# A change to a kernel

A Trainium2 kernel in raw Bass. Each change is traced through the code before it is run; then its result is given, and at the end why.

## The inputs

From the reference program:

~~~python
D_MODEL = 2048
BATCH = 1
SEQ = 256
DEPTH = 1
D_MIX = D_MODEL
D_POOL = D_MIX // 2
POOL_WINDOWS = (2, 4, 8, 16)
N_POOL_GROUPS = len(POOL_WINDOWS)
POOL_GROUP = D_POOL // N_POOL_GROUPS
D_ATTN = D_MIX - D_POOL
HEAD_DIM = 128
N_HEADS = D_ATTN // HEAD_DIM
IDX_HEADS = 16
IDX_DIM = 64
TOPK_MAX = 256
Q_BLOCK = 128
D_FF = 5632
CONV_WIDTH = 3
EPS = 1e-6
D_IN = D_POOL + 3 * D_ATTN + IDX_HEADS * IDX_DIM + IDX_DIM + IDX_HEADS
MOBA_HEADS = 8
MOBA_HEAD_DIM = 128
MOBA_WIDTH = MOBA_HEADS * MOBA_HEAD_DIM
MOBA_BLOCK = 256
MOBA_TOPK = 3
MOBA_Q_CHUNK = 64
PARTIAL_ROPE_DIM = MOBA_HEAD_DIM // 4
MLA_HEADS = 8
MLA_NOPE_DIM = 128
MLA_ROPE_DIM = 64
MLA_V_DIM = 128
MLA_Q_RANK = 512
MLA_KV_RANK = 256
MLA_WIDTH = MLA_HEADS * MLA_V_DIM
MLA_Q_BLOCK = 128
ROPE_THETA = 500000.0
D_FF_2 = -(-8 * D_MODEL // (3 * 256)) * 256
N_BRANCHES = 2
IN_SIZES = (MOBA_WIDTH, MOBA_WIDTH, MOBA_WIDTH, MLA_Q_RANK, MLA_KV_RANK, MLA_ROPE_DIM, N_BRANCHES * D_MODEL)
def setup_inputs(seed=0):
    out = dict(first_inputs(seed))
    for name, value in second_inputs(seed + 1).items():
        if name != "x":
            out[name + "_2"] = value
    return out
def setup_inputs(seed=0):
    import zlib
    import numpy as np
    out = dict(_drawn_inputs(seed))
    spreads = {}
    factors = {'pool_scale': 4.567,
     'q_norm_g': 8.0,
     'k_norm_g': 8.0,
     'ffn_norm_g': 3.956,
     'conv_b': 7.842,
     'attn_norm_2': 8.0,
     'q_norm_2': 8.0,
     'kv_norm_2': 8.0,
     'ffn_norm_2': 4.745,
     'final_norm_2': 2.813}
    for name, (base, spread) in spreads.items():
        noise = np.random.default_rng([zlib.crc32(name.encode()), seed]).standard_normal(out[name].shape)
        drawn = base * np.exp(spread * noise) if base else spread * noise
        out[name] = jnp.asarray(drawn.astype(out[name].dtype))
    for name, factor in factors.items():
        out[name] = (out[name] * factor).astype(out[name].dtype)
    return out
~~~

## The kernel

This version passes the check below. Parts that the changes do not touch are left out, as marked.

~~~python
import concourse.bass as bass
from concourse import mybir
from contextlib import ExitStack
import math
import numpy as np
F32 = mybir.dt.float32
F32R = mybir.dt.float32r
I32 = mybir.dt.int32
ALU = mybir.AluOpType
ACT = mybir.ActivationFunctionType
AX = mybir.AxisListType
P = 128
S = 256
NT = S // P
D = 2048
KT = D // P
CW = 512
KC = 2
KC_KW = 8
RING = 4
LEAD = 3
DFF = 5632
FT = DFF // P
PAIRS = DFF // CW
HD = 128
NH = 8
TOPK = 64
IDX_HEADS, IDX_DIM = 16, 64
KW = IDX_DIM + IDX_HEADS
WINDOWS = (2, 4, 8, 16)
ROPE_A, ROPE_B = 32, 64
EPS = 1e-6
FMIN = -3.4028234663852886e38
ROPE_THETA = 500000.0
ROUND = 1.5 * 2.0 ** 23
# ... lines 36 to 42 stand in the diff
CT = 2 * DFF // P
def rel_unit(u):
    return (0, 8 * u, 8, P) if u < 2 else (1, 4 * (u - 2), 4, S)
def plan():
    groups, first, at = [], [], {}
    def group(*g):
        first.append(first[-1] + len(groups[-1][3]) if groups else 0)
        groups.append(g)
        return first[-1] + len(g[3])
    def put(n, *step):
        at.setdefault(n, []).append(step)
    whole = list(range(KT // KC))
    def copy_out(n, kind, *dest):
        put(n, "evac", kind, len(groups) - 1, *dest)
        if kind == "stage" and dest[0] in ("q1", "k1"):
            put(n + 1, "headsq", dest[0], len(groups) - 1)
            put(n + 3, "headscale", dest[0], len(groups) - 1)
            put(n + 4, "turn_copy", dest[0], len(groups) - 1)
            put(n + 5, "copy2", *dest)
        elif kind == "stage" and dest[0] in ("qa", "ka"):
            put(n + 1, "rope", "a", len(groups) - 1)
            put(n + 4, "turn_copy", dest[0], len(groups) - 1)
            put(n + 5, "copy2", *dest)
        elif kind == "stage" and dest[0] == "qr":
            put(n + 1, "rope", "b", len(groups) - 1)
            put(n + 4, "turn_copy", dest[0], len(groups) - 1)
            put(n + 5, "copy2", *dest)
        elif kind == "stage":
            put(n + 1, "turn_copy", dest[0], len(groups) - 1)
            put(n + 2, "copy2", *dest)
# ... lines 73 to 81 left out
    def residual(n, g, b, gain):
# ... lines 83 to 86 left out
            put(b + 2, "split_x", n, gain, 0)
            put(b + 3, "split_x", n, gain, 1)
        else:
# ... lines 90 to 114 stand in the diff
                attend(b + 2 - 4 * half, "one", 2 * half); attend(b + 10 - 4 * half, "one", 2 * half + 1)
    for n in range(2):
        b = group("w_in", CW * n, CW, whole, "x")
        put(b, "evac", "stage", len(groups) - 1)
# ... lines 119 to 141 left out
    for name, col in (("qa", 0), ("ka", 1024), ("va", 2048)):
# ... lines 143 to 148 left out
    for name, col in (("qa", 0), ("ka", 1024), ("va", 2048)):
# ... lines 150 to 181 left out
        self.now, self.i, self.per = 0, None, 0
# ... lines 183 to 189 left out
def two_layer_kernel(nc, a, out):
    groups, first, at, up1, up2, n_end = plan()
# ... lines 192 to 196 left out
    with ctx:
        def sb(name, shape, dt=F32, c=ctx):
            return c.enter_context(nc.sbuf_tensor(name, shape, dt))
        def sem(name):
            return ctx.enter_context(nc.semaphore(name))
# ... lines 202 to 204 left out
        xT_hi, xT_lo = xT[:, :, 0], xT[:, :, 1]
        w_raw = sb("w_raw", [P, RING, KC, CW])
        w_hi, w_lo = sb("w_hi", [P, RING, KC, CW], F32R), sb("w_lo", [P, RING, KC, CW], F32R)
        stage = sb("stage", [P, 2, NT, CW])
# ... lines 209 to 212 left out
        cols = sb("cols", [P, G_ROWS + 4 * CT])
# ... lines 214 to 219 left out
        lsum, lmean = sb("lsum", [P, 2, NT]), sb("lmean", [P, 2, NT])
        lrstd = sb("lrstd", [P, 2, NT])
        negmax, psum_, pinv = sb("negmax", [P, 4]), sb("p_sum", [P, 4]), sb("p_inv", [P, 4])
# ... lines 223 to 228 stand in the diff
                v1 = sb("v1", [P, NT, NH * HD], F32, q)
                with ExitStack() as s:
                    qiT = sb("qiT", [P, IDX_HEADS // 2, S], F32, s)
# ... lines 232 to 235 left out
                isc = sb("isc", [P, KEYS], F32, q)
# ... lines 237 to 258 left out
                vb = sb("vb", [P, 2, NT, 2 * HD], F32, q)
                krT = sb("krT", [P, 2, S], F32, q)
                rtmp = sb("rtmp", [P, 2, CW], F32, q)
# ... lines 262 to 268 stand in the diff
        rel = half_a.rearrange("p a b -> p (a b)")
        last = stage[:].rearrange("p g t c -> p g (t c)")
        spare = w_raw[:].rearrange("p r k n -> p r (k n)")
        fgain = halves[:].rearrange("p s a b -> p (s a b)")
        acc = [[ctx.enter_context(nc.psum_tensor(f"acc{g}{t}", [P, CW], F32)) for t in range(NT)] for g in range(2)]
        T = [ctx.enter_context(nc.psum_tensor(f"bank{b}", [P, CW], F32)) for b in range(4)]
# ... lines 275 to 286 stand in the diff
        consts_set, squared, mean_ready, rstd_ready = sem("consts_set"), sem("squared"), sem("mean_ready"), sem("rstd_ready")
        split_full, split_hi, split_lo = sem("split_full"), sem("split_hi"), sem("split_lo")
        copy_full, copy_done = sem("copy_full"), sem("copy_done")
        heads_mean, heads_rstd, heads_scaled, roped = sem("heads_mean"), sem("heads_rstd"), sem("heads_scaled"), sem("roped")
        rel_full, rel_done, isc_added = sem("rel_full"), sem("rel_done"), sem("isc_added")
        scores_full, scores_masked, exp_done, p_ready = sem("scores_full"), sem("scores_masked"), sem("exp_done"), sem("p_ready")
        lat_mean, lat_rstd = sem("lat_mean"), sem("lat_rstd")
        gates_open, mixed, kr_zeroed = sem("gates_open"), sem("mixed"), sem("kr_zeroed")
        spread_full, spread_done, lows_out, joined = sem("spread_full"), sem("spread_done"), sem("lows_out"), sem("joined")
        conv_seeded, conv_done, silu_done = sem("conv_seeded"), sem("conv_done"), sem("silu_done")
        up_banks = [[*acc[par], *((T[2], T[3]) if par == G_UP1 % 2 else (T[0], T[1]))] for par in range(2)]
        hidden, hidden_hi, f_ready = sem("hidden"), sem("hidden_hi"), sem("f_ready")
        dve_step, pool_step, normalised = sem("dve_step"), sem("pool_step"), sem("normalised")
        normalised_act = sem("normalised_act")
        first_tile_done, last_added, last_squared, last_rstd, before_ready, root_ready = (sem(n) for n in (
# ... lines 302 to 326 left out
                c.now, c.i, c.per = start[k] + per[k] * (PAIRS - 1), None, 0
        @block.sync
# ... lines 329 to 337 stand in the diff
                sp.dma_start(w_raw[:, 0, 1], v[:, 1]).then_inc(w_loaded[0], 16)
                chunk.now += 1
            def load(name, col, width, c):
                if chunk.now >= RING:
                    sp.wait_ge(w_split_lo, chunk.value(1 - RING))
                slot = chunk.now % RING
                views = weight_view(name, col, width, c)
                for k, v in enumerate(views):
# ... lines 346 to 352 left out
                    sp.dma_start(d, v).then_inc(w_loaded[slot], 16)
# ... lines 354 to 359 left out
            while g < len(groups):
# ... lines 361 to 363 left out
                elif g == G_UP2:
                    with_loop(sp, {"chunk": chunk}, lambda j: pair(j, "w_gate_2", 0, "w_up_2", 0), {"chunk": 16})
                    g += 2 * PAIRS
# ... lines 367 to 377 stand in the diff
                            load(name, col, width, c)
                        if name == "w_down_2" and col == 0 and c == 16:
                            sp.dma_start(fgain, a["final_norm_2"].rearrange("(a n) -> a n", a=1).to_broadcast([P, D]))\
                              .then_inc(fgain_loaded, 16)
                    g += 1
            def store(t, lo_, hi_):
                sp.dma_start(out[0, t * P:(t + 1) * P, lo_:hi_], x[:, t, lo_:hi_]).then_inc(stored, 16)
            sp.wait_ge(normalised, 1)
            store(0, 0, 2 * CW)
            sp.wait_ge(normalised, 2)
            sp.wait_ge(normalised_act, 1)
            store(0, 2 * CW, D)
            sp.wait_ge(normalised, 3)
            store(1, 0, 2 * CW)
            sp.wait_ge(normalised, 4)
            store(1, 3 * CW, D)
# ... lines 394 to 403 stand in the diff
            pool.dma_start(pos_i[:], a["positions_2"][0, :].rearrange("(t p) -> p t", p=P),
                           allow_slow_non_contiguous=True).then_inc(const_loaded, 16)
            n_rstd, n_heads, n_roped, n_lat, steps = [0], [0], [0], [0], [0]
            def step(ins):
# ... lines 408 to 418 left out
            def on_rstd():
# ... lines 420 to 426 left out
            def on_rope(kind, g):
                pool.wait_ge(acc_taken[g % 2], 2 * (g // 2 + 1))
                pool.wait_ge(tables, 2)
                for t in range(NT):
# ... lines 431 to 444 left out
                    if steps[0]:
                        pool.wait_ge(pool_step, steps[0])
# ... lines 447 to 450 left out
                    pool.wait_ge(pool_step, steps[0])
# ... lines 452 to 461 left out
                pool.wait_ge(pool_step, steps[0])
                pool.sem_inc(roped, 1)
            mine = {"headsq": on_heads, "rstd": on_rstd, "rstd0": on_rstd, "lat_rstd": on_lat, "rope": on_rope}
            for n in range(n_end + 8):
                for step_, *args in at.get(n, []):
                    if step_ == "isc" and args[0] == 5:
                        pool.wait_ge(rel_full, 6)
                        pool.dma_start(pool_w[:], a["pool_w"].rearrange("w (k p) d -> p w k d", p=P)).then_inc(pool_loaded, 16)
# ... lines 470 to 476 left out
                pool.tensor_tensor(last_r[:, t:t + 1], sumsq[:, t, 3:4], minus_half[:, 0:1], ALU.pow).then_inc(last_rstd, 1)
        @block.tensor
# ... lines 479 to 491 stand in the diff
                slot = chunk.now % RING
                for t in range(NT):
                    o = acc[g][t][:, 0:width]
# ... lines 495 to 499 left out
            def last_columns(t, c, par, ends):
                slot = (chunk.now + c) % RING
                kt = (FT // KC - RING + c) * KC
                for k in range(KC):
                    h, l = f_hi[:, kt + k, t * P:(t + 1) * P], f_lo[:, kt + k, t * P:(t + 1) * P]
                    pe.matmul(acc[par][t][:], h, w_hi[:, slot, k], start=False, stop=False)
# ... lines 506 to 525 stand in the diff
                hi, lo = in_slot(w_hi, slot, KW), in_slot(w_lo, slot, KW)
                for k in range(KC_KW):
                    kt = c * KC_KW + k
                    h, l, o = hi[:, k * KW:(k + 1) * KW], lo[:, k * KW:(k + 1) * KW], acc[g][0][0:KW, 0:S]
# ... lines 530 to 533 left out
            def stationary(kind, kt):
# ... lines 535 to 544 left out
                if kind == "cq":
                    return cqT[:, 0, kt], cqT[:, 1, kt]
                return ckvT[:, 0, kt], ckvT[:, 1, kt]
            def stream(g, width, ks, kind, need=None, steps=None, table=True):
                if g is None or g >= 2:
# ... lines 550 to 560 stand in the diff
                        last = columns(c, k, width, stationary(kind, kc * KC + k),
                                       c == 0 and k == 0, c == len(ks) - 1 and k == KC - 1, group.now % 2)
                    if kind == "kw":
                        last = kw_columns(c, group.now % 2)
# ... lines 565 to 570 left out
                if g == len(groups) - 1:
                    for c in range(RING):
                        pe.wait_ge(w_split_lo, chunk.value(c + 1))
                        last = last_columns(0, c, group.now % 2, c == RING - 1)
                    last.then_inc(first_tile_done, 1)
                    for c in range(RING):
# ... lines 577 to 589 stand in the diff
                for t in range(NT):
                    last = turn(0, t * KW, stage[0:KW, g % 2, 0, t * P:(t + 1) * P], KW)
                last.then_inc(kw_turned, 1)
                free[0] = (kw_scaled, NT)
            def turn_ki():
                wait_bank(0)
                turn(0, 0, kdup[:, 0])
                turn(0, P, kdup[:, 1]).then_inc(copy_full, 1)
                copies.now += 1
                free[0] = (copy_done, copies.now)
            def four(bank, pick, done, n):
                for cc in range(2):
                    for t in range(NT):
                        last = turn(bank, cc * S + t * P, pick(cc, t))
                last.then_inc(done, 1)
            def turn_copy(name, g):
                if name in ("q1", "k1"):
                    scaled_n[0] += 1
                    pe.wait_ge(heads_scaled, scaled_n[0])
                elif name in ("qa", "ka", "qr"):
                    roped_n[0] += 1
                    pe.wait_ge(roped, roped_n[0])
# ... lines 612 to 618 left out
            def on_rel(u):
# ... lines 620 to 638 left out
            def on_scores(which, pair):
                wait_bank(2, 3)
                pe.wait_ge(copy_done, copies.now)
                for blk in range(2):
                    nk = P * (blk + 1)
                    for j in range(2):
                        q, k, _ = operands(which, pair, j)
# ... lines 646 to 731 left out
            def on_turn_kr():
                wait_bank(0)
                roped_n[0] += 1
                pe.wait_ge(roped, roped_n[0])
                turn(0, 0, krd[:, 0])
                turn(0, P, krd[:, 1]).then_inc(copy_full, 1)
                copies.now += 1
                free[0] = (copy_done, copies.now)
            def on_turn_kn(k, g):
                wait_bank(0)
                pe.wait_ge(acc_taken[g % 2], 2 * (g // 2 + 1))
# ... lines 743 to 749 stand in the diff
            def run(n):
                for step_, *args in at.get(n, []):
                    if step_ in mine:
                        mine[step_](*args)
            def warm(count):
# ... lines 755 to 776 stand in the diff
                taken_before(par)
                pe.wait_ge(split_lo, splits.value())
                for b in range(2):
                    four(b, lambda cc, t: stage[:, 0, t, (2 * b + cc) * P:(2 * b + cc + 1) * P], split_full, 1)
                splits.now += 2
            def up_turned(par, need, table):
                pe.wait_ge(acc_taken[par], 2 * group.turns(2))
                for c in range(KT // KC):
                    if need and c in need:
                        pe.wait_ge(*need[c])
                    pe.wait_ge(w_split_lo, chunk.value(1))
                    slot = chunk.now % RING
                    for whole in ((True, False) if c % 2 == 0 else (False, True)):
                        for k in range(KC):
                            kt = c * KC + k
# ... lines 792 to 816 left out
            def feed_forward(need):
# ... lines 818 to 824 left out
                counts = {"chunk": chunk, "group": group, "splits": splits}
                with_loop(pe, counts, pair, {"chunk": 16, "group": 2, "splits": 2})
                return {1: lambda: turn_product(1 - par)}
            g, steps = 0, None
# ... lines 829 to 839 stand in the diff
                    need = {c: (f_ready, c // 2 + 1) for c in range(0, FT // KC, 2)}
                elif name == "w_down_2" and col == 0:
                    need = {c: (split_lo, now - 2 * (PAIRS - 1) + c + 1) for c in range(FT // KC)}
                elif name == "w_uq_2" and col == 0:
                    need = {0: (split_lo, lats[0])}
                elif name == "w_ukv_2" and col == 0:
                    need = {0: (split_lo, lats[1])}
                elif name == "w_branch_a_2" and col == 0:
                    need = {0: (split_lo, now)}
# ... lines 849 to 851 left out
                elif g == G_UP2:
                    steps = feed_forward(need)
                    g += 2 * PAIRS
                else:
                    stream(g, width, ks, kind, need, steps)
                    steps = None
# ... lines 858 to 861 left out
        def _(act):
            chunk, loads = Count(), [Count() for _ in range(RING)]
            splits, copies, joins, convs, hiddens = Count(), Count(), Count(), Count(), Count()
            n_rstd, n_squared, n_att, n_rel = [0], [0], [0], [0]
            def split(name, width):
                slot = chunk.now % RING
                loads[slot].now += 2 if name == "w_uq_2" else 1
                act.wait_ge(w_loaded[slot], loads[slot].sixteens())
                if chunk.per or chunk.now >= RING:
                    act.wait_ge(w_used, chunk.value(1 - RING))
                act.activation(in_slot(w_hi, slot, width), in_slot(w_raw, slot, width), ACT.Copy).then_inc(w_split_hi, 1)
                chunk.now += 1
# ... lines 874 to 877 left out
            def on_evac(kind, g, *dest):
                finished(g)
                name, _, width, _, _ = groups[g]
# ... lines 881 to 883 left out
                for t in range(NT):
                    scale = rstd[:, t:t + 1]
                    if name in ("w_uq_2", "w_ukv_2"):
                        k = 0 if name == "w_uq_2" else 1
                        scale = lrstd[:, k, t:t + 1]
# ... lines 889 to 914 left out
            def on_copy2(name, half):
                act.wait_ge(gqk_ready, 1)
                for b in range(2):
                    dest, k = {"qi": (qiT, 4), "q1": (q1T, 4), "k1": (k1T, 4), "qa": (qaT, 0), "ka": (kaT, 0),
                               "qn": (qnT, 4), "qr": (qrT, 0)}[name]
                    scale = {"k1": gqk[:], "qa": HD ** -0.5, "qn": (HD + ROPE_B) ** -0.5, "qr": (HD + ROPE_B) ** -0.5}.get(name, 1.0)
# ... lines 921 to 952 left out
            def high(outs, bank, gain=None):
                splits.now += 1
                act.wait_ge(split_full, splits.now)
                n = len(outs)
                for k, o in enumerate(outs):
                    w = CW // n
                    scale = 1.0 if gain is None else cols[:, gain + k:gain + k + 1]
                    last = act.activation(o, T[bank][:, k * w:(k + 1) * w], ACT.Copy, scale=scale)
                last.then_inc(split_hi, 1)
# ... lines 962 to 988 left out
            def on_lat_square(kind, g):
                act.wait_ge(*taken(g))
                k, w = (0, 512) if kind == "cq" else (1, 256)
# ... lines 992 to 1004 stand in the diff
            def on_angles():
                act.wait_ge(angles, 1)
# ... lines 1007 to 1013 left out
            mine = {"evac": on_evac, "copy_kw": on_copy_kw, "copy_ki": on_copy_ki, "copy2": on_copy2, "relu": on_relu, "exp": on_exp,
                    "copy_p": on_copy_p, "copy_d": on_copy_d, "copy_kr": on_copy_kr, "copy_kn": on_copy_kn,
# ... lines 1016 to 1046 stand in the diff
                    act.activation(stage[:, par].rearrange("p t c -> p (t c)")[:, q * S:(q + 1) * S],
# ... lines 1048 to 1054 stand in the diff
                    last = act.activation(dest[:, q], stage[:, par].rearrange("p t c -> p (t c)")[:, q * S:(q + 1) * S],
                                          ACT.Identity, scale=cols[:, bass.ds(j * 4 + (k + 2 * CT), 1)],
                                          bias=cols[:, bass.ds(j * 4 + (k + 3 * CT), 1)])
# ... lines 1058 to 1062 left out
            def hidden_high(j):
# ... lines 1064 to 1066 left out
                act.activation(f_hi[:, bass.ds(j * 4, 4)], half_b, ACT.Copy).then_inc(hidden_hi, 1)
            def gate_silu(par):
                act.wait_ge(w_used, chunk.value(-LEAD - 1))
                act.wait_ge(rstd_ready, n_rstd[0])
                for t in range(NT):
                    act.activation(half_a.rearrange("p (t a) b -> p t (a b)", t=NT)[:, t], acc[par][t][:], ACT.Silu,
                                   scale=rstd[:, t:t + 1]).then_inc(acc_taken[par], 1)
            def product_high(j):
                for b in range(2):
                    splits.now += 1
                    act.wait_ge(split_full, splits.value())
                    act.activation(f_hi[:, bass.ds(j * 4 + 2 * b, 2)].rearrange("p a b -> p (a b)"), T[b][:], ACT.Copy).then_inc(split_hi, 1)
            def feed_forward(layer, g0):
# ... lines 1080 to 1085 left out
                def pair(j):
                    first_ = isinstance(j, int)
                    steps = {} if first_ else value_steps(j - 1)
# ... lines 1089 to 1106 left out
            g, steps = 0, {}
            while g < len(groups):
                if g in (G_UP1, G_UP2):
                    steps = feed_forward(1 if g == G_UP1 else 2, g)
                    g += 2 * PAIRS
                    continue
# ... lines 1113 to 1121 stand in the diff
                        steps[c - LEAD]()
                steps = {}
                g += 1
            for n in range(n_end - LEAD, n_end + 8):
                run(n)
            act.wait_ge(root_ready, 2)
            for t in range(NT):
# ... lines 1129 to 1132 left out
                act.activation(v, v, ACT.Copy, scale=last_r[:, t:t + 1]).then_inc(normalised_act, 1)
# ... lines 1134 to 1136 left out
        def _(dve):
            chunk = Count()
            step_n, splits, lows, convs, seeds, hiddens, silus = (Count() for _ in range(7))
# ... lines 1140 to 1145 left out
            def split(width):
                slot = chunk.now % RING
                chunk.now += 1
                dve.wait_ge(w_split_hi, chunk.value())
                dve.tensor_tensor(in_slot(w_lo, slot, width), in_slot(w_raw, slot, width),
                                  in_slot(w_hi, slot, width).bitcast(F32), ALU.subtract).then_inc(w_split_lo, 1)
# ... lines 1152 to 1239 left out
            def low(outs, his, bank, gain=None):
                splits.now += 1
                dve.wait_ge(split_hi, splits.now)
                n = len(outs)
                for k, (o, h) in enumerate(zip(outs, his)):
                    w = CW // n
                    b = T[bank][:, k * w:(k + 1) * w]
                    if gain is None:
                        last = dve.tensor_tensor(o, b, h.bitcast(F32), ALU.subtract)
                    else:
                        last = dve.scalar_tensor_tensor(o, b, cols[:, gain + k:gain + k + 1], h.bitcast(F32),
                                                        ALU.mult, ALU.subtract)
                last.then_inc(split_lo, 1)
# ... lines 1253 to 1280 left out
            def on_angles():
# ... lines 1282 to 1297 left out
            def on_times_gain(n):
# ... lines 1299 to 1307 left out
                if n == 2:
                    link(dve.tensor_reduce(sum_before, sumsq[:, :, 0:3], AX.X, ALU.add))
                    linked()
                    dve.tensor_scalar(sum_before, sum_before, D * EPS, None, ALU.add).then_inc(before_ready, 1)
            def on_rstd():
                n_squared[0] += 8
                mean(n_squared[0])
            def on_lat_rstd(kind):
# ... lines 1316 to 1318 left out
                dve.tensor_scalar(lmean[:, k], lsum[:, k], 1.0 / (512, 256)[k], EPS, ALU.mult, ALU.add).then_inc(lat_mean, 1)
            def on_turn_kr():
                dve.memset(krT[:], 0.0).then_inc(kr_zeroed, 1)
            def on_mix_a(n, g):
                finished(g)
                dve.wait_ge(gates_open, n + 1)
                for t in range(NT):
                    v = gate[:, n, 0, t]
                    dve.tensor_tensor(v, acc[g % 2][t][:], v, ALU.mult).then_inc(acc_taken[g % 2], 1)
            def on_mix_b(n, g):
                finished(g)
                for t in range(NT):
                    v = gate[:, n, 1, t]
                    dve.tensor_tensor(v, acc[g % 2][t][:], v, ALU.mult).then_inc(acc_taken[g % 2], 1)
# ... lines 1333 to 1336 left out
            mine = {"evac_kw": on_evac_kw, "headsq": on_headsq, "headscale": on_headscale, "isc": on_isc, "topk": on_topk,
                    "select": on_select, "mask": on_mask, "norm": on_norm, "split_y": on_split_y, "split_x": on_split_x,
                    "split_pool": on_split_pool, "split_lat": on_split_lat, "split_mix": on_split_mix, "res": on_res,
                    "rstd": on_rstd, "lat_rstd": on_lat_rstd, "mix_a": on_mix_a, "turn_kr": on_turn_kr, "mix_b": on_mix_b,
                    "rstd0": on_rstd, "angles": on_angles, "times_gain": on_times_gain}
            def run(n):
# ... lines 1343 to 1364 stand in the diff
                for q in range(4):
                    lows.now += 1
# ... lines 1367 to 1374 left out
                dve.tensor_tensor(v, v, rstd_row[:].unsqueeze(1).to_broadcast([P, 4, S]), ALU.mult).then_inc(joined, 1)
# ... lines 1376 to 1390 left out
            def multiply():
# ... lines 1392 to 1394 left out
                dve.tensor_tensor(half_b, half_a, half_b, ALU.mult).then_inc(hidden, 1)
            def hidden_low(j):
# ... lines 1397 to 1399 left out
                dve.tensor_tensor(f_lo[:, v], half_b, f_hi[:, v].bitcast(F32), ALU.subtract).then_inc(f_ready, 1)
# ... lines 1401 to 1408 left out
            def product_low(j):
                for b in range(2):
                    splits.now += 1
                    dve.wait_ge(split_hi, splits.value())
                    v = bass.ds(j * 4 + 2 * b, 2)
                    dve.tensor_tensor(f_lo[:, v].rearrange("p a b -> p (a b)"), T[b][:],
                                      f_hi[:, v].rearrange("p a b -> p (a b)").bitcast(F32), ALU.subtract).then_inc(split_lo, 1)
            def feed_forward(layer, g0):
# ... lines 1417 to 1422 left out
                def pair(j):
                    first_ = isinstance(j, int)
                    steps = {} if first_ else value_steps(j - 1)
# ... lines 1426 to 1440 left out
            g, steps = 0, {}
            while g < len(groups):
                if g in (G_UP1, G_UP2):
                    steps = feed_forward(1 if g == G_UP1 else 2, g)
                    g += 2 * PAIRS
                    continue
# ... lines 1447 to 1455 stand in the diff
                        steps[c - LEAD]()
                steps = {}
                g += 1
            for n in range(n_end - LEAD, n_end + 8):
# ... lines 1460 to 1462 left out
            for t in range(NT):
# ... lines 1464 to 1474 left out
                dve.tensor_scalar(x[:, t, 0:2 * CW], x[:, t, 0:2 * CW], r, None, ALU.mult).then_inc(normalised, 1)
                dve.tensor_scalar(v, v, r, None, ALU.mult).then_inc(normalised, 1)
_WHOLE = ["x", "w_in", "pool_w", "w_out", "w_up", "w_down", "positions_2", "final_norm_2"]
_LAYER = ["w_in_2", "w_uq_2", "w_ukv_2", "w_branch_a_2", "w_branch_b_2", "w_out_2", "w_gate_2", "w_up_2", "w_down_2"]
_GAINS = ["attn_norm_g", "ffn_norm_g", "attn_norm_2", "ffn_norm_2", "pool_scale", "q_norm_2", "kv_norm_2", "q_norm_g", "k_norm_g"]
def shape_constants():
# ... lines 1481 to 1488 left out
    return {"c_ident": np.eye(P, dtype=np.float32),
            "c_causal": np.ascontiguousarray(np.concatenate([causal[0:P, 0:P], causal[P:, :]], axis=1)),
            "c_pool": pool, "c_freq": np.ascontiguousarray(np.broadcast_to(freq.astype(np.float32), (P, 48)))}
def kernel(**inputs):
    import concourse.bacc as bacc
    from concourse.bass_utils import run_bass_kernel_spmd
# ... lines 1495 to 1502 stand in the diff
        view = nc.dram_tensor(f"in_{name}", value.shape, mybir.dt.from_np(value.dtype), kind="ExternalInput").ap()
        views[name] = view[0] if name in _LAYER else view
    out = nc.dram_tensor("out_0", (1, S, D), F32, kind="ExternalOutput").ap()
# ... lines 1506 to 1508 left out
~~~

## The check

Each version is built for the chip and then run in the instruction-level simulator with its race detector on. The run must end, and the outputs must be finite and agree with the reference within bounds. A version can fail by a data race, a semaphore race, a deadlock, NaN or inf, wrong values, a read of memory that it has not written, or a refusal by the build. The simulator fills memory that was never written with NaN and refuses most reads of bytes that still belong to an earlier tile.

## Change 1, to the kernel above

~~~diff
--- before.py
+++ after.py
@@ -36,7 +36,7 @@
 TWO_PI = (6.28125, 1.93500518798828125e-3, 3.019915981956753e-07)
 BIG = 3.3e38
 KEYS = P + S
-X_PIECES = ((0, 256), (256, 512), (512, 1024), (1024, 1536), (1536, D))
+XT_PIECES = ((0, 2), (2, 4), (4, 8), (8, 12), (12, KT))
 G_ATTN1, G_FFN1, G_ATTN2, G_FFN2, G_POOL, G_CQ, G_CKV, G_Q, G_K = 0, 16, 32, 48, 64, 72, 76, 78, 79
 G_ROWS = 80
 CONV_COL = G_ROWS
@@ -90,25 +90,23 @@
             put(b + 3, "times_gain", n)
         if n == 3:
             put(b + 3, "rstd")
-    for n, step in enumerate((1, 2, 3, 5)):
-        put(step, "square0", n)
-    put(6, "rstd0")
-    put(6, "turn_taps"); put(7, "copy_taps")
+    for n in range(4):
+        put(8 + n, "square0", n)
+    put(12, "rstd0")
     for n in range(2):
         b = group("w_in", 4096 + CW * n, CW, whole, "x")
-        copy_out(b, "stage", "qi", n)
-        if n == 0:
-            b = group("w_in", 5120, KW, list(range(KT // KC_KW)), "kw")
-            put(b, "copy_kw", len(groups) - 1); put(b + 1, "turn_kw", len(groups) - 1); put(b + 1, "evac_kw")
-            put(b + 3, "turn_ki"); put(b + 4, "copy_ki")
+        copy_out(b + (5 if n == 0 else 0), "stage", "qi", n)
+    b = group("w_in", 5120, KW, list(range(KT // KC_KW)), "kw")
+    put(b, "copy_kw", len(groups) - 1); put(b + 1, "turn_kw", len(groups) - 1); put(b + 1, "evac_kw")
+    put(b + 3, "turn_ki"); put(b + 4, "copy_ki")
     for u in range(6):
-        put(b + 3 + 2 * u, "rel", u); put(b + 4 + 2 * u, "relu", u); put(b + 4 + 2 * u, "isc", u)
+        put(b + 5 + 2 * u, "rel", u); put(b + 6 + 2 * u, "relu", u); put(b + 6 + 2 * u, "isc", u)
     for half in range(2):
         for name, col in (("q1", 1024), ("k1", 2048), ("v1", 3072)):
             b = group("w_in", col + CW * half, CW, whole, "x")
             copy_out(b, "v" if name == "v1" else "stage", name, half)
             if name == "q1" and half == 0:
-                for r, n in enumerate((7, 8, 10, 12, 13, 14, 15, 16)):
+                for r, n in enumerate((9, 10, 11, 12, 13, 14, 15, 16)):
                     put(b + n, "topk", r)
                 put(b + 17, "select")
             if name == "v1":
@@ -223,6 +221,8 @@
         sum_before, last_r, plus_half = hsum[:, 0, 0:NT], hmean[:, 0, 0:NT], hrstd[:, 0, 0:1]
         sb("place_inner", [P, 16])
         with ExitStack() as r:
+            with ExitStack() as s:
+                x_in = sb("x_in", [P, KT, S], F32, s)
             y_hi, y_lo = sb("y_hi", [P, KT, S], F32R, r), sb("y_lo", [P, KT, S], F32R, r)
             with ExitStack() as q:
                 q1T, k1T = sb("q1T", [P, NH, S], F32, q), sb("k1T", [P, NH, S], F32, q)
@@ -262,7 +262,6 @@
         with ExitStack() as r:
             f_hi, f_lo = sb("f_hi", [P, FT, S], F32R, r), sb("f_lo", [P, FT, S], F32R, r)
             rstd_row = sb("rstd_row", [P, S], F32, r)
-        rows = stage[:, 0].rearrange("p a b -> p (a b)")
         junk = half_b.rearrange("p a b -> p (a b)")
         pbuf = half_a.rearrange("p a b -> p (a b)")[:, 0:2 * KEYS]
         pT = half_b.rearrange("p a b -> p (a b)")[:, 0:2 * KEYS]
@@ -275,12 +274,13 @@
         w_loaded = [sem(f"w_loaded{i}") for i in range(RING)]
         w_split_hi, w_split_lo, w_used = sem("w_split_hi"), sem("w_split_lo"), sem("w_used")
         acc_taken = [sem("acc_taken0"), sem("acc_taken1")]
-        x_loaded = [sem(f"x_loaded{n}") for n in range(5)]
+        x_in_loaded = [sem(f"x_in_loaded{n}") for n in range(len(XT_PIECES))]
+        x_loaded = [sem(f"x_loaded{n}") for n in range(4)]
+        x_hi_ready, x_lo_ready = sem("x_hi_ready"), sem("x_lo_ready")
         w_first_loaded, w_first_hi, w_first_lo = sem("w_first_loaded"), sem("w_first_hi"), sem("w_first_lo")
-        const_loaded, ident_loaded, rows_loaded, taps_loaded, pool_loaded = (sem(n) for n in (
-            "const_loaded", "ident_loaded", "rows_loaded", "taps_loaded", "pool_loaded"))
+        const_loaded, ident_loaded, gains_loaded, taps_loaded, pool_loaded = (sem(n) for n in (
+            "const_loaded", "ident_loaded", "gains_loaded", "taps_loaded", "pool_loaded"))
         fgain_loaded, stored = sem("fgain_loaded"), sem("stored")
-        cols_turned, cols_ready, taps_turned, taps_ready = (sem(n) for n in ("cols_turned", "cols_ready", "taps_turned", "taps_ready"))
         kw_turned, kw_scaled = sem("kw_turned"), sem("kw_scaled")
         gqk_ready, angles, tables = sem("gqk_ready"), sem("angles"), sem("tables")
         warm_set = sem("warm_set")
@@ -329,9 +329,11 @@
         def _(sp):
             chunk = Count()
             def load_x(n):
-                lo_, hi_ = X_PIECES[n]
-                sp.dma_start(x[:, :, lo_:hi_],
-                             a["x"][0].rearrange("(t p) d -> p t d", p=P)[:, :, lo_:hi_]).then_inc(x_loaded[n], 16)
+                sp.dma_start(x[:, :, n * CW:(n + 1) * CW],
+                             a["x"][0].rearrange("(t p) d -> p t d", p=P)[:, :, n * CW:(n + 1) * CW]).then_inc(x_loaded[n], 16)
+            def load_turned(n):
+                lo_, hi_ = XT_PIECES[n]
+                sp.dma_start(x_in[:, lo_:hi_], a["x_turned"].rearrange("(k p) s -> p k s", p=P)[:, lo_:hi_]).then_inc(x_in_loaded[n], 16)
             def load_first(name, col):
                 v = weight_view(name, col, CW, 0)[0]
                 sp.dma_start(w_raw[:, 0, 0], v[:, 0]).then_inc(w_first_loaded, 16)
@@ -367,11 +369,10 @@
                 else:
                     name, col, width, ks, _ = groups[g]
                     for c in ks:
-                        if chunk.now < 3:
-                            load_x(chunk.now)
-                        elif chunk.now == 4:
-                            load_x(3)
-                            load_x(4)
+                        if chunk.now in (1, 2, 4, 5):
+                            load_turned({1: 1, 2: 2, 4: 3, 5: 4}[chunk.now])
+                        elif chunk.now in (7, 8, 9, 10):
+                            load_x(chunk.now - 7)
                         if chunk.now == 0:
                             load_first(name, col)
                         else:
@@ -394,10 +395,8 @@
             sp.wait_ge(stored, 16 * 5)
         @block.gpsimd
         def _(pool):
-            pool.wait_ge(w_split_lo, 1)
-            pool.dma_start(rows[0:CT, P:5 * P].rearrange("p (k c) -> p k c", c=P),
-                           a["taps"].rearrange("k (r c) -> r k c", c=P)).then_inc(taps_loaded, 16)
-            pool.wait_ge(w_split_lo, 8)
+            pool.wait_ge(w_split_lo, 16)
+            pool.dma_start(cols[:, CONV_COL:], a["columns"][:, CONV_COL:]).then_inc(taps_loaded, 16)
             pool.dma_start(causal[:], a["c_causal"]).then_inc(const_loaded, 16)
             pool.dma_start(pool_m[:], a["c_pool"]).then_inc(const_loaded, 16)
             pool.dma_start(cos[:, 0, :], a["c_freq"]).then_inc(const_loaded, 16)
@@ -479,13 +478,16 @@
         def _(pe):
             chunk, group, splits, copies = Count(), Count(), Count(), Count()
             rels, atts, pvs, lats = Count(), Count(), [0], []
-            roped_n, scaled_n, mix_n = [0], [0], [0]
+            roped_n, scaled_n, mix_n, turned_any = [0], [0], [0], []
             free = {}
             def wait_bank(*banks):
                 for b in banks:
                     if b in free:
                         pe.wait_ge(*free[b])
             def turn(bank, pos, src, part=P):
+                if not turned_any:
+                    pe.wait_ge(ident_loaded, 16)
+                    turned_any.append(True)
                 return pe.transpose(T[bank][:, pos:pos + part], src, ident[0:part, 0:part])
             def columns(c, k, width, operand, start, stop, g):
                 hi, lo = operand
@@ -506,20 +508,24 @@
                     pe.matmul(acc[par][t][:], h, w_lo[:, slot, k], start=False, stop=False)
                     last = pe.matmul(acc[par][t][:], l, w_hi[:, slot, k], start=False, stop=ends and k == KC - 1)
                 return last
-            def first_columns():
-                for k in range(KC):
-                    pe.wait_ge(*((w_first_hi, 1) if k == 0 else (w_split_hi, 1)))
-                    if k == 0:
-                        pe.wait_ge(split_hi, 1)
-                    for t in range(NT):
-                        pe.matmul(acc[0][t][:], xT_hi[:, k, t * P:(t + 1) * P], w_hi[:, 0, k], start=k == 0, stop=False)
-                    if k == 0:
-                        pe.wait_ge(split_lo, 1)
-                    for t in range(NT):
-                        pe.matmul(acc[0][t][:], xT_lo[:, k, t * P:(t + 1) * P], w_hi[:, 0, k], start=False, stop=False)
-                    pe.wait_ge(*((w_first_lo, 1) if k == 0 else (w_split_lo, 1)))
-                    for t in range(NT):
-                        last = pe.matmul(acc[0][t][:], xT_hi[:, k, t * P:(t + 1) * P], w_lo[:, 0, k], start=False, stop=False)
+            def first_columns(c):
+                slot = chunk.now % RING
+                parts = [(0,), (1,)] if c == 0 else [(0, 1)]
+                for ks in parts:
+                    kts = KC * c + ks[-1] + 1
+                    both = [(k, t) for k in ks for t in range(NT)]
+                    pe.wait_ge(*((w_first_hi, 1) if c == 0 and ks == (0,) else (w_split_hi, c + 1)))
+                    pe.wait_ge(x_hi_ready, kts)
+                    for k, t in both:
+                        pe.matmul(acc[0][t][:], xT_hi[:, KC * c + k, t * P:(t + 1) * P], w_hi[:, slot, k],
+                                  start=c == 0 and k == 0, stop=False)
+                    pe.wait_ge(x_lo_ready, kts)
+                    for k, t in both:
+                        pe.matmul(acc[0][t][:], xT_lo[:, KC * c + k, t * P:(t + 1) * P], w_hi[:, slot, k], start=False, stop=False)
+                    pe.wait_ge(*((w_first_lo, 1) if c == 0 and ks == (0,) else (w_split_lo, c + 1)))
+                    for k, t in both:
+                        last = pe.matmul(acc[0][t][:], xT_hi[:, KC * c + k, t * P:(t + 1) * P], w_lo[:, slot, k],
+                                         start=False, stop=c == KT // KC - 1 and k == KC - 1)
                 return last
             def kw_columns(c, g):
                 slot = chunk.now % RING
@@ -550,11 +556,11 @@
                     pe.wait_ge(acc_taken[group.now % 2], 2 * group.turns(2))
                 in_turn = ks[:-RING] if g == len(groups) - 1 else ks
                 for c, kc in enumerate(in_turn):
-                    starting = g == 0 and c == 0
+                    starting = g == 0
                     if need and c in need:
                         pe.wait_ge(*need[c])
                     if starting:
-                        last = first_columns()
+                        last = first_columns(c)
                     else:
                         pe.wait_ge(w_split_lo, chunk.value(1))
                     for k in range(0 if kind == "kw" or starting else KC):
@@ -577,13 +583,6 @@
                         last_columns(1, c, group.now % 2, c == RING - 1).then_inc(w_used, 1)
                     chunk.now += RING
                 group.now += 1
-            def on_turn_taps():
-                wait_bank(0)
-                pe.wait_ge(taps_loaded, 16)
-                for k in range(4):
-                    last = turn(0, k * CT, rows[0:CT, (k + 1) * P:(k + 2) * P], CT)
-                last.then_inc(taps_turned, 1)
-                free[0] = (taps_ready, 1)
             def turn_kw(g):
                 wait_bank(0)
                 pe.wait_ge(acc_taken[g % 2], 2 * (g // 2 + 1))
@@ -743,7 +742,7 @@
                 four(0, lambda cc, t: stage[:, g % 2, t, 2 * cc * P:(2 * cc + 1) * P], copy_full, 1)
                 copies.now += 1
                 free[0] = (copy_done, copies.now)
-            mine = {"turn_taps": on_turn_taps, "turn_kw": turn_kw, "turn_ki": turn_ki, "turn_copy": turn_copy, "rel": on_rel, "scores": on_scores,
+            mine = {"turn_kw": turn_kw, "turn_ki": turn_ki, "turn_copy": turn_copy, "rel": on_rel, "scores": on_scores,
                     "turn_p": on_turn_p, "pv": on_pv, "pool_d": on_pool_d, "pool_y": on_pool_y,
                     "turn_x": on_turn_x, "turn_lat": on_turn_lat, "turn_mix": on_turn_mix,
                     "turn_kr": on_turn_kr, "turn_kn": on_turn_kn, "spread": on_spread}
@@ -755,22 +754,7 @@
                 for _ in range(count):
                     pe.matmul(acc[1][0][:], w_lo[:, RING - 1, 0, 0:P], w_lo[:, RING - 1, 0], start=True, stop=True)
             pe.wait_ge(warm_set, 1)
-            warm(6)
-            pe.wait_ge(rows_loaded, 16)
-            pe.wait_ge(ident_loaded, 16)
-            turn(0, 0, rows[0:G_ROWS, 0:P], G_ROWS).then_inc(cols_turned, 1)
-            free[0] = (cols_ready, 1)
-            def turn_input(m):
-                piece = m if m < 2 else 1 + m // 2
-                pe.wait_ge(x_loaded[piece], 16)
-                b = (m + 1) % 4
-                wait_bank(b)
-                four(b, lambda cc, t: x[:, t, (2 * m + cc) * P:(2 * m + cc + 1) * P], split_full, 1)
-                splits.now += 1
-                free[b] = (split_lo, splits.now)
-            turn_input(0)
-            warm(3)
-            turn_input(1)
+            warm(8)
             def taken_before(par):
                 pe.wait_ge(acc_taken[par], 2 * group.turns(2, -1) + 2)
             def turn_product(par):
@@ -829,11 +813,8 @@
             while g < len(groups):
                 name, col, width, ks, kind = groups[g]
                 now, need = splits.now, {}
-                if g == 0:
-                    need = {c: (split_lo, c + 1) for c in range(1, 8)}
-                    steps = {c: lambda m=c + 2: turn_input(m) for c in range(6)}
-                elif name == "w_out" and col == 0:
-                    need = {0: (split_lo, 13), 5: (split_lo, 14), 6: (split_lo, 15), 7: (split_lo, 16)}
+                if name == "w_out" and col == 0:
+                    need = {0: (split_lo, 5), 5: (split_lo, 6), 6: (split_lo, 7), 7: (split_lo, 8)}
                 elif g in (G_UP1, G_UP2, G_IN2) or name == "w_out_2" and col == 0:
                     need = {0: (split_lo, now), 6: (split_lo, now + 1), 7: (split_lo, now + 2)}
                 elif name == "w_down" and col == 0:
@@ -992,13 +973,11 @@
                 for t in range(NT):
                     square(stage[:, g % 2, t, 0:w], t, lsum[:, k, t:t + 1])
             def on_square0(n):
+                act.wait_ge(x_loaded[n], 16)
                 for t in range(NT):
                     square(x[:, t, n * CW:(n + 1) * CW], t, sumsq[:, t, n:n + 1])
             def on_rstd():
                 n_rstd[0] += 1
-            def on_copy_taps():
-                act.wait_ge(taps_turned, 1)
-                act.activation(cols[:, CONV_COL:CONV_COL + 4 * CT], T[0][:, 0:4 * CT], ACT.Copy).then_inc(taps_ready, 1)
             def on_copy_spread():
                 act.wait_ge(spread_full, 1)
                 act.activation(rstd_row[:], T[0][:, 0:S], ACT.Copy).then_inc(spread_done, 1)
@@ -1016,31 +995,31 @@
                     "split_y": on_split_y, "split_x": on_split_x, "split_pool": on_split_pool,
                     "split_lat": on_split_lat, "split_mix": on_split_mix, "square": on_square,
                     "lat_square": on_lat_square, "rstd": on_rstd, "sigmoid": on_sigmoid,
-                    "square0": on_square0, "rstd0": on_rstd, "copy_taps": on_copy_taps, "angles": on_angles,
+                    "square0": on_square0, "rstd0": on_rstd, "angles": on_angles,
                     "copy_spread": on_copy_spread}
             def run(n):
                 for step_, *args in at.get(n, []):
                     if step_ in mine:
                         mine[step_](*args)
-            def input_high(m):
-                high([xT_hi[:, 2 * m], xT_hi[:, 2 * m + 1]], (m + 1) % 4, G_ATTN1 + 2 * m)
+            def input_high(c):
+                if any(lo_ == KC * c for lo_, _ in XT_PIECES):
+                    act.wait_ge(x_in_loaded[[lo_ for lo_, _ in XT_PIECES].index(KC * c)], 16)
+                for kt in range(KC * c, KC * (c + 1)):
+                    act.activation(xT_hi[:, kt], x_in[:, kt], ACT.Copy,
+                                   scale=cols[:, G_ATTN1 + kt:G_ATTN1 + kt + 1]).then_inc(x_hi_ready, 1)
+            act.dma_start(cols[:, 0:G_ROWS], a["columns"][:, 0:G_ROWS]).then_inc(gains_loaded, 16)
+            act.dma_start(x_in[:, 0:KC], a["x_turned"].rearrange("(k p) s -> p k s", p=P)[:, 0:KC]).then_inc(x_in_loaded[0], 16)
             act.dma_start(ident[:], a["c_ident"]).then_inc(ident_loaded, 16)
-            act.dma_start(rows[0:G_ROWS, 0:P], a["gains"]).then_inc(rows_loaded, 16)
-            act.wait_ge(cols_turned, 1)
-            act.activation(cols[:, 0:G_ROWS], T[0][:, 0:G_ROWS], ACT.Copy).then_inc(cols_ready, 1)
-            act.wait_ge(cols_ready, 1)
-            input_high(0)
             act.wait_ge(w_first_loaded, 16)
             act.activation(w_hi[:, 0, 0], w_raw[:, 0, 0], ACT.Copy).then_inc(w_first_hi, 1)
             loads[0].now += 1
             act.wait_ge(w_loaded[0], loads[0].sixteens())
             act.activation(w_hi[:, 0, 1], w_raw[:, 0, 1], ACT.Copy).then_inc(w_split_hi, 1)
             chunk.now += 1
-            input_high(1)
-            split("w_in", CW)
-            for m in (2, 3):
+            act.wait_ge(gains_loaded, 16)
+            for c in range(1, LEAD + 1):
+                input_high(c)
                 split("w_in", CW)
-                input_high(m)
             def move_lows(par):
                 act.wait_ge(w_used, chunk.value(-LEAD - 1))
                 for q in range(4):
@@ -1048,7 +1027,7 @@
                                    up_banks[par][q][:, S:2 * S], ACT.Copy).then_inc(lows_out, 1)
             def seed(par, dest, j, base):
                 joins.now += 1
-                act.wait_ge(taps_ready, 1)
+                act.wait_ge(taps_loaded, 16)
                 act.wait_ge(joined, joins.value())
                 for q in range(4):
                     k = CONV_COL + base + q
@@ -1113,9 +1092,9 @@
                 name, _, width, ks, _ = groups[g]
                 for c in range(len(ks)):
                     if chunk.now < first[g] + c + 1:
-                        split(name, width)
                         if g == 0:
                             input_high(c)
+                        split(name, width)
                     if chunk.now - 1 - LEAD >= 0:
                         run(first[g] + c - LEAD)
                     if c - LEAD in steps:
@@ -1343,22 +1322,28 @@
                 for step_, *args in at.get(n, []):
                     if step_ in mine:
                         mine[step_](*args)
-            def input_low(m):
-                low([xT_lo[:, 2 * m], xT_lo[:, 2 * m + 1]], [xT_hi[:, 2 * m], xT_hi[:, 2 * m + 1]], (m + 1) % 4, G_ATTN1 + 2 * m)
+            def input_low(kts):
+                for kt in kts:
+                    dve.wait_ge(x_hi_ready, kt + 1)
+                    dve.scalar_tensor_tensor(xT_lo[:, kt], x_in[:, kt], cols[:, G_ATTN1 + kt:G_ATTN1 + kt + 1],
+                                             xT_hi[:, kt].bitcast(F32), ALU.mult, ALU.subtract).then_inc(x_lo_ready, 1)
             dve.memset(w_lo[:, RING - 1, 0].bitcast(F32), 1.0).then_inc(warm_set, 1)
             dve.memset(minus_half[:], -0.5).then_inc(consts_set, 1)
-            dve.wait_ge(cols_ready, 1)
-            input_low(0)
+            dve.wait_ge(gains_loaded, 16)
+            dve.wait_ge(x_in_loaded[0], 16)
+            for kt in range(KC):
+                dve.tensor_scalar(xT_hi[:, kt], x_in[:, kt], cols[:, G_ATTN1 + kt:G_ATTN1 + kt + 1], None,
+                                  ALU.mult).then_inc(x_hi_ready, 1)
+            input_low((0,))
             dve.wait_ge(w_first_hi, 1)
             dve.tensor_tensor(w_lo[:, 0, 0], w_raw[:, 0, 0], w_hi[:, 0, 0].bitcast(F32), ALU.subtract).then_inc(w_first_lo, 1)
+            input_low((1,))
             chunk.now += 1
             dve.wait_ge(w_split_hi, chunk.value())
             dve.tensor_tensor(w_lo[:, 0, 1], w_raw[:, 0, 1], w_hi[:, 0, 1].bitcast(F32), ALU.subtract).then_inc(w_split_lo, 1)
-            input_low(1)
-            split(CW)
-            for m in (2, 3):
+            for c in range(1, LEAD + 1):
+                input_low((KC * c, KC * c + 1))
                 split(CW)
-                input_low(m)
             dve.tensor_tensor(gqk[:], cols[:, G_Q:G_Q + 1], cols[:, G_K:G_K + 1], ALU.mult).then_inc(gqk_ready, 1)
             def join(par):
                 h = stage[:, par].rearrange("p t c -> p (t c)")
@@ -1447,9 +1432,9 @@
                 name, _, width, ks, _ = groups[g]
                 for c in range(len(ks)):
                     if chunk.now < first[g] + c + 1:
+                        if g == 0:
+                            input_low((KC * c, KC * c + 1))
                         split(width)
-                        if g == 0:
-                            input_low(c)
                     if chunk.now - 1 - LEAD >= 0:
                         run(first[g] + c - LEAD)
                     if c - LEAD in steps:
@@ -1495,8 +1480,10 @@
     nc = bacc.Bacc("TRN2", target_bir_lowering=False, num_devices=1)
     arrays, views = {}, {}
     laid_out = {n: inputs[n] for n in _WHOLE + _LAYER}
-    laid_out["gains"] = np.concatenate([np.reshape(inputs[n], (-1, P)) for n in _GAINS])
-    laid_out["taps"] = np.concatenate([inputs["conv_w"], np.reshape(inputs["conv_b"], (1, -1))])
+    laid_out["x_turned"] = inputs["x"][0].T
+    gains = np.concatenate([np.reshape(inputs[n], (-1, P)) for n in _GAINS])
+    taps = np.concatenate([inputs["conv_w"], np.reshape(inputs["conv_b"], (1, -1))])
+    laid_out["columns"] = np.concatenate([gains, np.reshape(taps, (-1, P))]).T
     for name, value in (laid_out | shape_constants()).items():
         value = np.ascontiguousarray(value)
         arrays[f"in_{name}"] = value
~~~

### Trace

1. Inventory, in diff order.
- `XT_PIECES` replaces `X_PIECES`: five tile ranges, with edges 0, 2, 4, 8, 12, 16.
- `plan`: `square0` moves to steps 8..11 and `rstd0` to 12. Taps steps are removed, the kw group is placed after both qi groups, and the `rel` and `topk` offsets move.
- New SBUF tensor `x_in` [128,16,256], in a stack closed before `y_hi`. The `rows` view is gone.
- Semaphores: `x_in_loaded[5]`, `x_loaded[4]`, `x_hi_ready`, `x_lo_ready` and `gains_loaded` are new or resized. `cols_*`, `taps_turned`, `taps_ready` and `rows_loaded` are gone.
- SP: loads the turned pieces at chunks 1, 2, 4, 5 and x at chunks 7..10.
- Pool: a DMA into `cols[:, CONV_COL:]` after `w_split_lo` 16.
- PE: `turn` gets an ident wait, `first_columns(c)` covers all of group 0, taps and `turn_input` are removed, `warm(8)`, and the w_out needs fall by 8.
- ACT: `square0` waits on `x_loaded`, `input_high` reads `x_in`, `seed` waits on `taps_loaded`, and two startup DMAs are changed.
- DVE: startup writes `xT_hi` 0 and 1; `input_low` works per tile.
- Host: `x_turned` and `columns`.

2. Space and lifetime of `x_in`. It takes 16*256*4 = 16384 bytes per partition. Its stack closes at once and `y_hi` has the same size, so `x_in` lies over `y_hi` if the allocator hands back the freed bytes. The peak then does not grow. The last readers of `x_in` are `input_high(7)` and `input_low((14, 15))`, in group 0. `y_hi` is written by `split_y`, after attention, by ACT. DVE's reads of `x_in` raise `x_lo_ready`, PE waits for 16 of them in group 0, and attention depends on that group. The reuse is ordered.

3. Do the pieces cover what is read? ACT loads tiles 0..1 on `x_in_loaded[0]`. SP maps chunk 1 to piece 1 (tiles 2..3), 2 to 4..7, 4 to 8..11 and 5 to 12..15. `input_high(c)` waits at 2c in {2, 4, 8, 12}, which is c = 1, 2, 4, 6. Startup runs c = 1, 2, 3. In the loop, with `chunk.now` = 4, the condition `chunk.now < first[g] + c + 1` holds from c = 4 to 7. Every tile is written once and every piece has a waiter; DVE waits on piece 0. This matches.

4. Gains and taps. `cols[:, 0:80]` is written by ACT's DMA. ACT and DVE both wait for `gains_loaded` 16 before using it. The taps DMA starts at column 80, a disjoint range, and `seed` waits for `taps_loaded` 16. The other conv tap readers on DVE are in lines left out. The host array has 80 + 4*88 rows/4 blocks each of 88, i.e. 80 + 352 = 432 rows, transposed to [128, 432], which matches `G_ROWS + 4 * CT`.

5. Split counts. PE, ACT and DVE each lose eight input splits. The w_out needs go from 13..16 to 5..8, a shift of exactly eight on every side. Consistent.

6. `x_hi_ready`: who increments it? DVE: `dve.tensor_scalar(xT_hi[:, kt], ...).then_inc(x_hi_ready, 1)` for kt = 0, 1. ACT: `act.activation(xT_hi[:, kt], ...).then_inc(x_hi_ready, 1)` for kt = 2..15. Waiters: DVE at kt + 1 in `input_low`, and PE at `kts` = 1, 2, 4, ..., 16. Can ACT's first increment arrive before DVE's two? ACT before `input_high(1)` waits on `w_first_loaded`, `w_loaded[0]`, `gains_loaded` 16 and `x_in_loaded[1]` 16. None of these comes from DVE. DVE before its first increment waits on `gains_loaded` and `x_in_loaded[0]`. Piece 0 is DMA'd from the ACT queue and piece 1 from SP. The Trainium skill's DMA page says completion is not FIFO even per issuing engine, and nothing orders transfers across the 16 engines. So piece 1 may land first, and DVE may lag in any case.

7. Run of that case: ACT finishes kt = 2, so `x_hi_ready` = 1. PE waits `x_hi_ready` 1 for tile 0, and the wait is met. `w_first_hi` is already 1. PE reads `xT_hi[:, 0]`, which DVE has not yet written. The DVE wait `dve.wait_ge(x_hi_ready, 1)` guarding its own read of `xT_hi[:, 0]` can also be met by ACT's increment. Is any later edge able to repair this? ACT's `split` waits for `w_used` only when `chunk.now >= RING`, hence not for chunks 1..3. No printed line orders ACT's startup increments after DVE's, or after the waits for 1 and 2. One wait can be met by different increments: a semaphore race.

8. `x_lo_ready` is incremented by DVE only, in order. PE waits for 1 and 2, then 4 and so on. This one has a single source and is sound.

9. Warm-up, and the waits removed with `turn_input`. PE `warm(8)` reads `w_lo[:, RING - 1, 0]`, slot 3. DVE later writes slot 3 in the third startup `split(CW)` (chunk 3) after `w_split_hi` 4. Before, `input_low(1)` and `input_low(2)` stood ahead of that split and waited on `split_hi`, which ACT raised after PE's `split_full`, issued behind the warm matmuls. Now DVE waits on `gains_loaded`, `x_in_loaded[0]`, `x_hi_ready`, `w_first_hi` and `w_split_hi`, all from DMA, ACT or DVE. ACT waits on nothing from PE until chunk 4. So the write of `w_lo[:, 3, 0]` is unordered with the warm reads: a data race as well, met later, at chunk 3.

10. `first_columns` for c = 1..7. It uses slot c % 4, waits `w_split_hi` c + 1 and `w_split_lo` c + 1, with start only at c = 0, k = 0 and stop at c = 7, k = 1. The slots and flags are right. The first turn waits for the identity. `square0` waits for its own `x_loaded[n]`; SP issues those at chunks 7..10, before later loads, and the ring lets SP advance, so no cycle appears.

11. Weighing. Two ordering faults exist on all schedules: the two-engine `x_hi_ready` with its waits for 1 and 2, and the warm-up reads of slot 3 against DVE's split of chunk 3. The first is met earlier, as ACT's kt = 2 increment precedes chunk 3's split in ACT's own order. With real timing the values would likely come out right, so the race detector is what should object. The forecast is a semaphore race, with a data race on `w_lo` slot 3 as the second candidate.

Verdict before the run: it fails with a semaphore race (chance of passing: 4 in 100).

### Result

The version failed with a semaphore race.

~~~text
SemaphoreRace: Activation (I-9949) increments semaphore 118:x_hi_ready from 2 to 3 and is not ordered after DVE (I-12595)'s wait for it >= 1, which can be met by DVE (I-12592) (incremented it to 1) and also by this update: on hardware the wait may pass after either.
~~~

## Trying a fix

Steps 6 and 7 found it: the message's Activation update of x_hi_ready from 2 to 3 is kt = 2, and DVE's wait >= 1 guards kt = 0. ACT must first wait for both DVE increments. Step 9's warm-up race gets a DVE wait on w_used.

~~~diff
--- before.py
+++ after.py
@@ -1018,4 +1018,5 @@
             chunk.now += 1
             act.wait_ge(gains_loaded, 16)
+            act.wait_ge(x_hi_ready, KC)
             for c in range(1, LEAD + 1):
                 input_high(c)
@@ -1344,4 +1345,6 @@
             for c in range(1, LEAD + 1):
                 input_low((KC * c, KC * c + 1))
+                if c == RING - 1:
+                    dve.wait_ge(w_used, 1)
                 split(CW)
             dve.tensor_tensor(gqk[:], cols[:, G_Q:G_Q + 1], cols[:, G_K:G_K + 1], ALU.mult).then_inc(gqk_ready, 1)
~~~

ACT's increments now follow both DVE increments, so waits for 1 and 2 have one source. PE finishes chunk 0 after its warm matmuls, so w_used 1 orders DVE's write of slot 3 behind them. Chunk 0 needs nothing from chunk 3, so no cycle appears. The increment of w_used likely sits in left-out lines, though ACT's ring wait fixes its count. A hidden fault in moved steps or in the reuse of x_in remains the main risk. Chance of passing: 82 in 100.

The patched version passed the check.

The pass confirms that both added orders build and finish; it does not test the `w_used` hunk alone, and the patched version was not run on a chip. The patch cures the race. It gives up the overlap of ACT's tile 2 with DVE's first two tiles and holds slot 3's low part until chunk 0 is used, where the last warm matmul would do. "ACT must first wait" is too strong: a separate semaphore for DVE's two tiles would also serve. The place of `w_used`'s increment was guessed at left-out lines.

## Why change 1 failed

An increment that a wait did not count is safe when it is ordered after that wait, or after the increments that the wait counted. ACT's increment for tile 2 was ordered after neither DVE's wait for 1 nor the DVE increment which that wait counts. The rule is that of a wait for at least a count, and it is why ACT's wait for `KC` serves. Before the change ACT alone wrote `xT_hi` and raised `split_hi` for it, so one in-order producer stood behind each count.

A chip could be harmed (not run). If piece 1 lands before piece 0, ACT's tile 2 can meet PE's wait for 1 before DVE has written tile 0, and PE then multiplies an unwritten `xT_hi[:, 0]`. The DMA page says completion is not FIFO even per issuing engine, so nothing forces piece 0 to land first.

The trace in hindsight. The forecast of a semaphore race was right. Step 6 decided it by listing both producers and ACT's waits, and step 7 followed the early increment to PE's read. The message names DVE's wait for 1, which step 7 said ACT's increment can meet; the pair that step 7 ran to its end, PE's wait, is not in the message. Step 9's second fault is not confirmed by a message of its own: the failing run stopped at the first, and the patched version mended both at once. Step 2 leaned on left-out `split_y` lines and on how the allocator reuses bytes. The pass of the patched version agrees with steps 3, 4, 5, 8 and 10, whose lines it leaves alone.

To carry over. When a change lets a second engine raise a semaphore that counts tiles, list every producer for each threshold, and check that no later producer's increment can arrive before the increments that an earlier threshold's waits are meant to count.
